# A change to a kernel

A Trainium2 kernel in Tile. Each change is traced through the code before it is run; then its result is given, and at the end why.

## The inputs

From the reference program:

~~~python
D_MODEL = 1024
BATCH = 1
SEQ = 1024
DEPTH = 1
DA_HEADS = 4
DA_HEAD_DIM = 64
DA_Q_BLOCK = 128
SW_HEADS = 8
SW_KV_HEADS = 2
SW_HEAD_DIM = 64
SW_WINDOW = 128
D_FF = 2816
CONV_WIDTH = 3
EPS = 1e-6
NEG_INF = -1e30
N_BRANCHES = 2
DA_QK_WIDTH = DA_HEADS * 2 * DA_HEAD_DIM
DA_V_WIDTH = DA_HEADS * 2 * DA_HEAD_DIM
SW_Q_WIDTH = SW_HEADS * SW_HEAD_DIM
SW_KV_WIDTH = SW_KV_HEADS * SW_HEAD_DIM
IN_SPLITS = (DA_QK_WIDTH, DA_QK_WIDTH, DA_V_WIDTH, SW_Q_WIDTH, SW_KV_WIDTH, SW_KV_WIDTH, D_MODEL, D_MODEL)
IN_COLS = 3 * DA_QK_WIDTH + SW_Q_WIDTH + 2 * SW_KV_WIDTH + N_BRANCHES * D_MODEL
kernel_name = "hybrid_diffattn_swa_sinks_convffn"
_drawn_inputs = setup_inputs
def setup_inputs(seed: int = 0) -> dict:
    key = jax.random.key(seed)
    ks = jax.random.split(key, 18)
    f32 = jnp.float32
    nrm = lambda k, shape, s: jax.random.normal(k, shape, f32) * s
    return {
        "x": nrm(ks[0], (BATCH, SEQ, D_MODEL), 1.0),
        "norm_mix_w": 1.0 + nrm(ks[1], (DEPTH, D_MODEL), 0.02),
        "w_in": nrm(ks[2], (DEPTH, D_MODEL, IN_COLS), D_MODEL ** -0.5),
        "lambda_q1": nrm(ks[3], (DEPTH, DA_HEAD_DIM), 0.1),
        "lambda_k1": nrm(ks[4], (DEPTH, DA_HEAD_DIM), 0.1),
        "lambda_q2": nrm(ks[5], (DEPTH, DA_HEAD_DIM), 0.1),
        "lambda_k2": nrm(ks[6], (DEPTH, DA_HEAD_DIM), 0.1),
        "subln_w": 1.0 + nrm(ks[7], (DEPTH, 2 * DA_HEAD_DIM), 0.02),
        "sinks": nrm(ks[8], (DEPTH, SW_HEADS), 0.5),
        "w_br_da": nrm(ks[9], (DEPTH, DA_V_WIDTH, D_MODEL), DA_V_WIDTH ** -0.5),
        "w_br_sw": nrm(ks[10], (DEPTH, SW_Q_WIDTH, D_MODEL), SW_Q_WIDTH ** -0.5),
        "w_mix_out": nrm(ks[11], (DEPTH, D_MODEL, D_MODEL), D_MODEL ** -0.5),
        "norm_ffn_w": 1.0 + nrm(ks[12], (DEPTH, D_MODEL), 0.02),
        "w_up": nrm(ks[13], (DEPTH, D_MODEL, 2 * D_FF), D_MODEL ** -0.5),
        "conv_w": nrm(ks[14], (DEPTH, CONV_WIDTH, 2 * D_FF), CONV_WIDTH ** -0.5),
        "conv_b": nrm(ks[15], (DEPTH, 2 * D_FF), 0.02),
        "w_down": nrm(ks[16], (DEPTH, D_FF, D_MODEL), D_FF ** -0.5),
        "norm_final_w": 1.0 + nrm(ks[17], (D_MODEL,), 0.02),
    }
def setup_inputs(seed=0):
    import zlib
    import numpy as np
    out = dict(_drawn_inputs(seed))
    spreads = {}
    factors = {'norm_mix_w': 3.219,
     'lambda_q1': 4.548,
     'lambda_k1': 3.298,
     'lambda_q2': 64.0,
     'subln_w': 6.116,
     'sinks': 32.133,
     'norm_ffn_w': 4.194,
     'conv_b': 4.136,
     'norm_final_w': 8.241}
    for name, (base, spread) in spreads.items():
        noise = np.random.default_rng([zlib.crc32(name.encode()), seed]).standard_normal(out[name].shape)
        drawn = base * np.exp(spread * noise) if base else spread * noise
        out[name] = __import__('jax').numpy.asarray(drawn.astype(out[name].dtype))
    for name, factor in factors.items():
        out[name] = (out[name] * factor).astype(out[name].dtype)
    return out
~~~

## The kernel

This version passes the check below. Parts that the changes do not touch are left out, as marked.

~~~python
import math
from contextlib import ExitStack, nullcontext
import numpy as np
import concourse.bass as bass
import concourse.tile as tile
from concourse import mybir
from concourse.masks import make_identity
F32 = mybir.dt.float32
F32R = mybir.dt.float32r
AF = mybir.ActivationFunctionType
ALU = mybir.AluOpType
PSUM = bass.MemoryType.PSUM
DRAM = bass.MemoryType.DRAM
P = 128
D = 1024
T = 1024
KC = D // P
NB = T // P
H2 = 512
DFF = 2816
NF = DFF // P
EPS = 1e-6
RAW = 3
HP, HPB, HR = 7, 13, 11
STORE = (1, 6)
DEFER = (2, 4)
HK = NF // 2
CUTS = ((0, 6), (6, 11))
LPAD, RPAD = 480, 480
LAM_INIT = 0.2
STAGES = ("P1", "P2", "P5", "P6", "P3", "P7", "P4")
HALVES = ((2,), (0, 0, 0, 0, 1, 0, 1, 0), (0, 0, 0, 0, 1, 0, 1, 0), (0, 0, 0, 0, 1, 0, 1, 0), (0, 0, 0, 1, 1, 0, 1, 0), (1, 0, 1, 0, 1, 0, 1, 0), (0, 0, 1, 0, 1, 0, 1, 0), (4,))
NEGMASK = 1e30
C_NM, C_NF, C_NO, C_CB, C_CW, C_SUB, C_QS, C_SINK, C_LAM = 0, 8, 16, 24, 68, 200, 201, 205, 213
NVEC = C_LAM + 256
class Trunk:
    def __init__(self, tc, ins, out):
        self.tc, self.nc = tc, tc.nc
        (self.xT, self.w_in, self.w_br, self.w_mix, self.w_up, self.w_dn,
         self.vecs_d, self.bias_d) = ins
        self.out = out
        self.uid = 0
        self.stores = []
        self.uw = None
        self.front = None
        self.hs, self.defer, self.late = {}, [], []
    def name(self, s):
        self.uid += 1
        return f"{s}_{self.uid}"
    def tl(self, pool, shape, tag, dt=F32, **kw):
        return pool.tile(shape, dt, tag=tag, name=self.name(tag), **kw)
    def next_w(self, n=2):
        self.ahead(n)
        return self.wq.pop(0)
    def ahead(self, n):
        while len(self.wq) < n and self.wsrc and (self.wsrc[0][1] != "pair" or self.uw):
            src, nk, *eng = self.wsrc.pop(0)
            if nk == "pair":
                first, skip = eng or (False, 0)
                self.wq.append(self.split_pair(*self.sum_pair(src, first), skip))
            else:
                self.wq.append(self.load_w(src, nk, *eng))
        for i in range(min(2, len(self.wsrc)) if self.deep else 0):
            if len(self.wsrc[i]) == 2:
                self.wsrc[i] += None, None, self.load_raw(*self.wsrc[i])
    def sums_of(self):
        nc, d = self.nc, self.sd
        row = lambda m, r: self.w_dn[m].rearrange("p k c -> p (k c)")[:, r * HK * P:(r + 1) * HK * P]
        copy = lambda n, src: lambda m: nc.sync.dma_start(d[n][m], src(m))
        add = lambda n, o, r: lambda m: nc.gpsimd.dma_start(d[n][m], row(m + o, r), accum_op=ALU.add)
        for step in (copy("P5", lambda m: row(m + 4, 0)), copy("P7", lambda m: row(m + 4, 0)), add("P5", 4, 1), add("P7", 0, 0),
                     copy("P6", lambda m: d["P5"][m]), add("P6", 0, 0), copy("P3", lambda m: d["P6"][m]), add("P3", 0, 1)):
            for m in range(4):
                step(m)
                yield
    def sum_pair(self, src, first=False, idle=None):
        nc = self.nc
        g = self.tl(self.wp, [P, 2, 4, P], "raw", bufs=RAW)
        nc.sync.dma_start(g.rearrange("p a k c -> p (a k) c"), src[0])
        v = self.tl(self.wp, [P, 2, 4, P], "raw", bufs=RAW) if first and not idle else self.tl(self.uw, [P, 2, 4, P], idle or "rv", bufs=2)
        self.sync = nc.sync.dma_start(v.rearrange("p a k c -> p (a k) c"), src[1]).ins
        sa, sb = (self.tl(self.sfp[0], [P, 2, 4, P], self.sfp[1]) for _ in range(2))
        tt = nc.gpsimd.tensor_tensor
# ... lines 84 to 86 left out
        self.sum = tt(sb[:, 1], g[:, 1], sa[:, 1], ALU.subtract).ins
        return g, v, sa, sb
    def split_pair(self, g, v, sa, sb, skip=0, end=4):
        nc = self.nc
        ops = {}
        for pool, h, l, src, names in ((self.wp, "wh", "wl", g, ("A11", "A12")), (self.uw, "sh", "sl", sa, ("S1", "S2")),
# ... lines 93 to 98 left out
            if src is g:
                self.front = cast.ins, low.ins
            for i, name in enumerate(names):
                ops[name] = hi[:, i], lo[:, i]
        return ops
    def load_raw(self, src, nk):
        raw = self.tl(self.wp, [P, nk, P], "raw", bufs=RAW)
        self.nc.sync.dma_start(raw.rearrange("p (m k) c -> p m k c", m=src.shape[1]) if len(src.shape) == 4 else raw, src)
        return raw
    def load_w(self, src, nk=KC, eng=None, pool=None, raw=None):
        nc = self.nc
        if raw is None:
            raw = self.load_raw(src, nk)
        pool, h, l = pool or (self.wp, "wh", "wl")
        wh = self.tl(pool, [P, nk, P], h, F32R)
        self.hi = nc.scalar.copy(wh, raw)
        wl = self.tl(pool, [P, nk, P], l, F32R)
        self.lo = (eng or nc.vector).tensor_tensor(wl, raw, wh.bitcast(F32), ALU.subtract)
        return wh, wl
    def mm3_both(self, ps, w, act, kcs=range(KC), late=(), o=0):
        kcs = list(kcs)
        early = [k for k in kcs if k not in late]
        for ks in (early, list(late)):
            for hf in range(2):
                if ks:
                    self.mm3(ps[:, hf * H2:(hf + 1) * H2], w, act, hf, ks, ks[0] == kcs[0], ks[-1] == kcs[-1], o)
    def mm3(self, ps, w, act, half, kcs=range(KC), first=True, last=True, o=0):
        nc = self.nc
        wh, wl = w
        kcs = list(kcs)
        for n, kc in enumerate(kcs):
            ah, al = act(kc, half)
            nc.tensor.matmul(ps, wh[:, kc + o, :], ah, start=first and n == 0, stop=False)
            nc.tensor.matmul(ps, wh[:, kc + o, :], al, start=False, stop=False)
            nc.tensor.matmul(ps, wl[:, kc + o, :], ah, start=False, stop=last and n == len(kcs) - 1)
    def col_sums(self, ps, sqs, n, c0):
        for b in range(n):
            for k, sq in enumerate(sqs):
                self.nc.tensor.matmul(ps[:, c0 + b:c0 + b + 1], sq[:, b * P:(b + 1) * P], self.ones,
                                      start=k == 0, stop=k == len(sqs) - 1)
    def rstd_cols(self, ssq_ps, n, width):
        nc = self.nc
        ms = self.tl(self.st, [P, 8], "ms")
        nc.vector.tensor_scalar(ms[:, :n], ssq_ps[:, :n], 1.0 / width, EPS, ALU.mult, ALU.add)
        rs = self.tl(self.st, [P, 8], "rs", bufs=2)
        self.pow = nc.gpsimd.tensor_tensor(rs[:, :n], ms[:, :n], self.mhalf[:, :n], ALU.pow)
        return rs
    def spread(self, ps, rs, b0, n=4):
        for b in range(n):
            self.nc.tensor.transpose(ps[:, b * P:(b + 1) * P], rs[:, b0 + b:b0 + b + 1].to_broadcast([P, P]), self.ident)
    def run(self):
        nc, tc = self.nc, self.tc
        with ExitStack() as ctx:
            for side, n in (("left", LPAD), ("right", RPAD)):
                pad = ctx.enter_context(tc.tile_pool(name=f"pad_{side}", bufs=1, side=side))
                pad.tile([P, n // 4], F32, name=f"pad_{side}_t")
            self.cp = ctx.enter_context(tc.tile_pool(name="cp", bufs=1))
            self.st = ctx.enter_context(tc.tile_pool(name="st", bufs=4))
            self.dp = ctx.enter_context(tc.tile_pool(name="dp", bufs=1, space=DRAM))
            self.ident = self.cp.tile([P, P], F32, name="ident")
            make_identity(nc, self.ident)
            self.ones = self.cp.tile([P, 1], F32, name="ones")
            nc.gpsimd.memset(self.ones, 1.0)
            self.mhalf = self.cp.tile([P, 8], F32, name="mhalf")
            nc.gpsimd.memset(self.mhalf, -0.5)
            self.vecs = self.cp.tile([P, NVEC], F32, name="vecs")
            warm = self.cp.tile([P, 1], F32, name="warm")
            nc.scalar.dma_start(self.vecs[:, C_NM:C_NM + KC], self.vecs_d[:, C_NM:C_NM + KC])
            self.warm = lambda: nc.scalar.activation(warm, self.ones, AF.Exp)
            self.rstd = self.cp.tile([P, T], F32, name="rstd")
            self.gd = self.dp.tile([16, P, T], F32, name="gd")
            self.x2d = self.dp.tile([8, P, T], F32, name="x2d")
            self.hd = self.dp.tile([NF, P, T], F32, name="hd")
            self.yd = self.dp.tile([8, P, T], F32, name="yd")
            self.sd = {n: self.dp.tile([4, P, HK * P], F32, name="sd" + n) for n in ("P5", "P6", "P3", "P7")}
            self.wp = ctx.enter_context(tc.tile_pool(name="wp", bufs=2))
            self.qd = self.dp.tile([18, 2, P, T], F32, name="qd")
            self.xctx = ExitStack()
            self.xp = self.xctx.enter_context(tc.tile_pool(name="xp", bufs=1, side="right", reuse_waits="tile"))
# ... lines 178 to 180 left out
            self.psS = self.pctx.enter_context(tc.tile_pool(name="psS", bufs=2, space=PSUM, reuse_waits="tile"))
            self.psT = self.pctx.enter_context(tc.tile_pool(name="psT", bufs=2, space=PSUM, reuse_waits="tile"))
            self.psG = self.pctx.enter_context(tc.tile_pool(name="psG", bufs=2, space=PSUM, reuse_waits="tile"))
            gctx = ExitStack()
            self.gpool = gctx.enter_context(tc.tile_pool(name="gp", bufs=2, reuse_waits="tile"))
# ... lines 186 to 211 left out
    def project(self):
        nc, tc = self.nc, self.tc
        self.xh = [self.xp.tile([P, T], F32R, name=f"xh{k}") for k in range(KC)]
        self.xl = [self.xp.tile([P, T], F32R, name=f"xl{k}") for k in range(KC)]
        self.xact = lambda kc, hf: (self.xh[kc][:, hf * H2:(hf + 1) * H2], self.xl[kc][:, hf * H2:(hf + 1) * H2])
        with ExitStack() as ctx:
            e = ctx.enter_context
            psA = self.psT = e(tc.tile_pool(name="psA", bufs=8, space=PSUM, reuse_waits="tile"))
            tx = e(tc.tile_pool(name="tx", bufs=1, side="right", reuse_waits="tile"))
            self.uw = e(tc.tile_pool(name="uwa", bufs=2, reuse_waits="tile"))
            self.sfp = e(tc.tile_pool(name="sfa", bufs=2, reuse_waits="tile")), "sf"
            ts = [[[tx.tile([P, T], F32R, name=f"t{n}{p}{k}") for p in "hl"] for n in ("13", "42")] for k in range(4)]
# ... lines 224 to 228 left out
            def blocks(n, kcs):
                wh, wl = ws[n]
                for kc in kcs:
                    for hf in range(2):
                        xh, xl = self.xact(kc, hf)
                        nc.tensor.matmul(ps[n][hf], wh[:, kc, :], xh, start=kc == 0, stop=False)
                        nc.tensor.matmul(ps[n][hf], wh[:, kc, :], xl, start=False, stop=False)
                        nc.tensor.matmul(ps[n][hf], wl[:, kc, :], xh, start=False, stop=kc == rows[-1])
            def diffs(k):
                (a, a2), (b, b2) = ([xr[r][:, hf * H2:(hf + 1) * H2] for hf in range(2)] for r in (k, k + 4))
                tt = nc.vector.tensor_tensor
                tt(a, a2, a, ALU.subtract)
                tt(a2, b2, a2, ALU.subtract)
                tt(b2, b2, a, ALU.subtract)
                tt(b, b2, b, ALU.subtract)
            def parts(k):
                for n, r in enumerate((k, k + 4)):
                    self.split(*ts[k][n], xr[r])
# ... lines 247 to 253 left out
            for _ in range(8):
                nc.tensor.matmul(ps[2][1], zero[:, :P], zero, start=True, stop=True)
            def fetch(n, k0, k1, eng=None):
                src, raw = (t[:, :, k0:k1] for t in w3[n][:2])
                (eng or nc.sync).dma_start(raw, src)
            def piece(n, k0, k1):
                raw, wh, wl = (t[:, :, k0:k1] for t in w3[n][1:])
                nc.scalar.copy(wh, raw)
                nc.vector.tensor_tensor(wl, raw, wh.bitcast(F32), ALU.subtract)
            with tc.tile_pool(name="xrp", bufs=6, reuse_waits="tile") as xrp:
                def fetch_x(kc, a=0, b=T):
                    if a == 0:
                        xr[kc] = self.tl(xrp, [P, T], "xr")
                    nc.sync.dma_start(xr[kc][:, a:b], self.xT[kc, :, a:b])
                def cut(kc, a=0, b=T):
                    x = xr[kc][:, a:b]
                    nc.scalar.mul(self.xh[kc][:, a:b], x, wcol(kc))
                    nc.vector.scalar_tensor_tensor(self.xl[kc][:, a:b], x, wcol(kc), self.xh[kc][:, a:b].bitcast(F32), ALU.mult, ALU.subtract)
                def load(kc):
                    fetch_x(kc)
                    cut(kc)
                    for n in range(3):
                        blocks(n, [kc])
                def square(kc):
                    x = xr[kc]
                    if kc == rows[0]:
                        nc.scalar.activation(acc, x, AF.Square)
                    else:
                        sq = self.tl(self.sfp[0], [P, T], "sf")
                        nc.scalar.activation(sq, x, AF.Square)
                        nc.vector.tensor_tensor(acc, acc, sq, ALU.add)
                def scale(k):
                    for kc in (k, k + 4):
                        nc.scalar.mul(xr[kc], xr[kc], wcol(kc))
# ... lines 288 to 334 left out
                for k in range(1, 4):
                    if k == 3:
                        us = [self.tl(xrp, [P, T], "xr") for _ in range(3)]
                        for hf in range(2):
                            for u, hv in zip(us, ps):
                                cols = slice(hf * H2, (hf + 1) * H2)
                                nc.vector.tensor_tensor(u[:, cols], hv[hf], self.rstd[:, cols], ALU.mult)
                    scale(k)
                    diffs(k)
                    parts(k)
                pg.append(bank())
                self.mm3(pg[1], wg, self.xact, 1)
                for m, u in zip(self.plain, us):
# ... lines 348 to 354 left out
            tp = e(tc.tile_pool(name="tpa", bufs=1, reuse_waits="tile"))
            for m in self.plain[3:]:
                for hf, p in enumerate(pg):
                    g = self.tl(tp, [P, H2], ("u3", "u4")[hf])
                    nc.scalar.copy(g, p)
# ... lines 360 to 365 left out
            prods = (("P1", "A11", "B11"), ("P2", "A12", "B21"), ("P5", "S1", "T1"), ("P7", "S3", "T3"), ("P3", "S4", "B22"),
                     ("P6", "S2", "T2"), ("P4", "A22", "T4"))
            for j, ms in enumerate(self.pairs):
                w = self.next_w()
                pp = {}
# ... lines 371 to 375 left out
                for m, u in zip(ms, us):
                    if self.kind[m] == "g":
                        nc.sync.dma_start(self.gd[m - 18], u)
                    else:
                        nc.gpsimd.tensor_tensor(u, u, self.rstd, ALU.mult)
                        self.keep(m, u, (tp, "hi"))
        self.uw = None
    def recombine(self, ps, us, tp, o):
# ... lines 384 to 394 left out
        tt(c21, u3, ps["P4"], ALU.subtract)
    def keep(self, m, u, to):
        nc = self.nc
        if self.kind[m] == "v":
            nc.sync.dma_start(self.qd[m, 0], u)
            return
        hi = self.tl(to[0], [P, T], to[1], F32R)
        if self.kind[m] == "q":
            s = -0.125 * 4.0 ** (m + 1) if m < 4 else self.vecs[:, C_QS + m - 12:C_QS + m - 11]
            nc.scalar.mul(hi, u, s)
            nc.vector.scalar_tensor_tensor(u.bitcast(F32R), u, s, hi.bitcast(F32), ALU.mult, ALU.subtract)
        else:
            nc.scalar.copy(hi, u)
            nc.vector.tensor_tensor(u.bitcast(F32R), u, hi.bitcast(F32), ALU.subtract)
        nc.sync.dma_start(self.qd[m, 0], hi.bitcast(F32))
        nc.sync.dma_start(self.qd[m, 1], u)
    def attention(self):
        nc, tc = self.nc, self.tc
        with ExitStack() as ctx:
            e = ctx.enter_context
            self.ap = e(tc.tile_pool(name="ap", bufs=1, side="right", reuse_waits="tile"))
            self.fpool = e(tc.tile_pool(name="fyp", bufs=1, side="right", reuse_waits="tile"))
            ap = self.ap
            lt = self.tl(self.gpool, [P, 64], "g", bufs=2)
            ls = self.st.tile([P, 4], F32, name="ls")
# ... lines 420 to 424 left out
            self.neglam = self.cp.tile([P, 1], F32, name="neglam")
            nc.vector.tensor_tensor(self.neglam, ls[:, 3:4], ls[:, 2:3], ALU.subtract)
            nc.vector.tensor_scalar(self.neglam, self.neglam, LAM_INIT, None, ALU.subtract)
            self.nsink = self.cp.tile([P, 8], F32, name="nsink")
            nc.vector.tensor_scalar(self.nsink, self.vecs[:, C_SINK:C_SINK + 8], -1.0, None, ALU.mult)
            self.subw = self.cp.tile([P, 1], F32, name="subw")
            nc.vector.tensor_scalar(self.subw, self.vecs[:, C_SUB:C_SUB + 1], 1.0 - LAM_INIT, None, ALU.mult)
            self.bias = ap.tile([P, T + 256], F32, name="bias")
            nc.sync.dma_start(self.bias, self.bias_d)
            later = []
            st = self.q_stacks(0), self.kv_stacks(0)
# ... lines 436 to 462 left out
                st = None
                if u < 4:
                    later = self.da_norm(u, y)
            self.flush(0)
    def store(self, dst, src):
        self.stores.append((dst, src))
    def flush(self, keep):
        while len(self.stores) > keep:
            self.nc.scalar.dma_start(*self.stores.pop(0))
    def back_half(self, m, hf):
        if hf == 0:
            self.pw = self.next_w()
        ps = self.tl(self.psG, [P, H2], "g")
        self.mm3(ps, self.pw, self.xact, hf)
        g = self.tl(self.gpool, [P, H2], "g", bufs=2)
        self.nc.scalar.copy(g, ps)
        self.nc.scalar.dma_start(self.gd[m - 18, :, hf * H2:(hf + 1) * H2], g)
    def q_stacks(self, u):
        r = []
        for m in ((u,), (12, 13), (14, 15))[max(u - 3, 0)]:
            for c in range(2):
                a, b = slice(c * 64, c * 64 + 64), slice(64 - c * 64, 128 - c * 64)
                s = self.tl(self.ap, [P, T], "u", F32R, bufs=11)
                for part, to in enumerate((a, b)):
                    self.nc.sync.dma_start(s[to].bitcast(F32), self.qd[m, part, a])
                r.append(s)
        return r
    def k_stack(self, m, c):
        r = []
        for part in range(2):
            t = self.tl(self.ap, [P, T], "u", F32R, bufs=11)
            for to in range(2):
                self.nc.sync.dma_start(t[64 * to:64 * to + 64].bitcast(F32), self.qd[m, part, c * 64:c * 64 + 64])
            r.append(t)
        return r
    def kv_stacks(self, u):
        return [self.k_stack(4 + u, c) for c in range(2)] if u < 4 else self.k_stack(16, u - 4)
    def v32(self, m):
        v = self.tl(self.fpool, [P, T], "f", bufs=2)
        self.nc.sync.dma_start(v, self.qd[m, 0])
        return v
    def v_parts(self, u):
        nc = self.nc
        v32 = self.v32(8 + u)
        vh = self.tl(self.ap, [P, NB, P], "v", F32R, bufs=3)
        vl = self.tl(self.ap, [P, NB, P], "v", F32R, bufs=3)
        for b0 in (0, 4):
            ps = self.tl(self.psT, [P, 4, P], "t")
            for b in range(4):
                nc.tensor.transpose(ps[:, b, :], v32[:, (b0 + b) * P:(b0 + b + 1) * P], self.ident)
            nc.scalar.copy(vh[:, b0:b0 + 4, :], ps)
            nc.vector.tensor_tensor(vl[:, b0:b0 + 4, :], ps, vh[:, b0:b0 + 4, :].bitcast(F32), ALU.subtract)
        self.vhl = (vh, vl)
    def da_at(self, r):
        t = {}
        for g in range((2 * r + 2 + 3) // 4):
            for part in range(2):
                t[g, part] = self.tl(self.ap, [P, 4, 256], "aT", F32R, bufs=5)
        for part in range(2):
            j = 2 * r + 1
            self.nc.gpsimd.memset(t[j // 4, part][:, j % 4, 0:P].bitcast(F32), 0.0)
        return t
    def da_step(self, h, i, st, aT):
        nc, ap = self.nc, self.ap
        q, k = st
        slope = 4.0 ** -(h + 1)
        w = (i + 1) * P
        lo = P if w == 640 else 0
        cuts = ((0, 256),) if i == 0 else ((0, w),) if w <= H2 else ((0, H2 - lo), (H2 - lo, w))
        pr = []
        for c in range(2):
            sc = self.tl(self.psS, [P, T], "sc")
            qs = q[c][:, i * P:(i + 1) * P]
            for part in range(2):
                for n0, n1 in cuts:
                    nc.tensor.matmul(sc[:, lo + n0:lo + n1], qs, k[c][part][:, n0:n1], start=part == 0, stop=part == 1)
            L = self.tl(ap, [P, T], "L", bufs=4)
            s = self.tl(self.st, [P, 4], "sm", bufs=8)
            o = 896 - i * P
            nc.vector.tensor_tensor_reduce(L[:, :w], sc[:, lo:lo + w], self.bias[:, o:o + w], slope, 3e38, ALU.add, ALU.min, s[:, 0:1])
            nc.scalar.activation(L[:, :w], L[:, :w], AF.Exp, bias=s[:, 0:1], scale=-1.0, accum_out=s[:, 1:2] if c else self.s0[:, i:i + 1])
            pr.append(L)
        nc.vector.reciprocal(s[:, 2:3], s[:, 1:2])
        nc.vector.tensor_scalar(s[:, 3:4], self.s0[:, i:i + 1], s[:, 2:3], self.neglam, ALU.mult, ALU.mult)
        nc.vector.scalar_tensor_tensor(pr[0][:, :w], pr[1][:, :w], s[:, 3:4], pr[0][:, :w], ALU.mult, ALU.add)
        qo = (i % 2) * P
        for j0 in range(0, i + 1, 4):
            nj = min(4, i + 1 - j0)
            ps = self.tl(self.psT, [P, 4, P], "t")
            for j in range(nj):
                nc.tensor.transpose(ps[:, j, :], pr[0][:, (j0 + j) * P:(j0 + j + 1) * P], self.ident)
            hi, lo = aT[j0 // 4, 0], aT[j0 // 4, 1]
            nc.scalar.copy(hi[:, :nj, qo:qo + P], ps[:, :nj, :])
            nc.vector.tensor_tensor(lo[:, :nj, qo:qo + P], ps[:, :nj, :], hi[:, :nj, qo:qo + P].bitcast(F32), ALU.subtract)
    def da_av(self, h, r, aT, y):
        nc = self.nc
        vh, vl = self.vhl
        ps = self.tl(self.psT, [P, H2], "t")
        nj = 2 * r + 2
        for j in range(nj):
            hi, lo = aT[j // 4, 0][:, j % 4, :], aT[j // 4, 1][:, j % 4, :]
            nc.tensor.matmul(ps[:, :256], vh[:, j, :], hi, start=j == 0, stop=False)
            nc.tensor.matmul(ps[:, :256], vh[:, j, :], lo, start=False, stop=False)
            nc.tensor.matmul(ps[:, :256], vl[:, j, :], hi, start=False, stop=j == nj - 1)
        nc.scalar.copy(y[:, r * 256:(r + 1) * 256], ps[:, :256])
    def da_norm(self, h, y):
        nc, ap = self.nc, self.ap
        sqs, s0 = [], self.s0
        for hf in range(2):
            sqs.append(self.tl(ap, [P, H2], "sq", bufs=1))
            nc.scalar.activation(sqs[hf], y[:, hf * H2:(hf + 1) * H2], AF.Square)
            if hf == 0:
# ... lines 575 to 577 left out
        def sums():
            self.col_sums(ssq, sqs[1:], 4, 4)
            r0, t = (self.tl(self.st, [P, NB], "ms") for _ in range(2))
            nc.vector.reciprocal(r0, s0)
            nc.vector.tensor_tensor(t, r0, r0, ALU.mult)
            nc.vector.tensor_tensor(t, t, ssq[:, :NB], ALU.mult)
            rs = self.rstd_cols(t, 8, P)
            nc.gpsimd.tensor_tensor(rs, rs, r0, ALU.mult)
            box.append(rs)
        def half(hf):
            ps = self.tl(self.psT, [P, H2], "t")
            self.spread(ps, box[0], hf * 4)
            yy = y[:, hf * H2:(hf + 1) * H2]
            nc.vector.scalar_tensor_tensor(yy, yy, self.subw, ps, ALU.mult, ALU.mult)
            if hf == 1:
                self.store(self.yd[h], y)
        return [sums, lambda: half(0), lambda: half(1)]
    def sw_v(self, v32):
        nc = self.nc
        self.vsw = [self.tl(self.ap, [P, 4, 2, 2, 64], "v", F32R, bufs=3) for _ in range(2)]
        for n, t in enumerate(self.vsw):
            ps = self.tl(self.psT, [P, 4, 2, 64], "t")
            for b in range(4):
                nc.tensor.transpose(ps[:, b], v32[:, (4 * n + b) * P:(4 * n + b + 1) * P], self.ident)
            nc.scalar.copy(t[:, :, :, 0, :], ps)
            for g in range(2):
                nc.vector.tensor_tensor(t[:, :, g, 1, :], ps[:, :, g, :], t[:, :, g, 0, :].bitcast(F32), ALU.subtract)
    def sw_step(self, g, n, st):
        nc, ap = self.nc, self.ap
        q, k = st
        k0 = max(n - 1, 0) * P
        w = P if n == 0 else 256
        bo = T + (P if n == 0 else 0)
        sc = self.tl(self.psS, [P, 4, 256], "sc")
        s = self.tl(self.st, [P, 4, 4], "sw", bufs=4)
        L = self.tl(ap, [P, 4, 256], "L", bufs=4)
        for h in range(4):
            for part in range(2):
                nc.tensor.matmul(sc[:, h, :], q[h][:, n * P:(n + 1) * P], k[part][:, k0:k0 + 256], start=part == 0, stop=part == 1)
        a, at, we = (0, w, w + 1) if n == 0 else (1, 0, w)
        nc.gpsimd.tensor_copy(L[:, :, at:at + 1], self.nsink[:, 4 * g:4 * g + 4].unsqueeze(2))
        for h in range(4):
            slope, ns = 2.0 ** -(4 * g + h + 1), self.nsink[:, 4 * g + h:4 * g + h + 1]
            nc.vector.tensor_tensor_reduce(L[:, h, a:w], sc[:, h, a:w], self.bias[:, bo + a:bo + w], slope, ns, ALU.add, ALU.min, s[:, 0, h:h + 1])
        for h in range(4):
            nc.scalar.activation(L[:, h, :we], L[:, h, :we], AF.Exp, bias=s[:, 0, h:h + 1], scale=-1.0, accum_out=s[:, 2, h:h + 1])
        nc.vector.reciprocal(s[:, 3, :], s[:, 2, :])
        if n:
            nc.gpsimd.memset(L[:, :, 0:1], 0.0)
        for h in range(4):
            self.last = nc.vector.tensor_scalar(L[:, h, a:w], L[:, h, a:w], s[:, 3, h:h + 1], None, ALU.mult)
        po = self.tl(self.psT, [P, H2], "t")
        nblk = w // P
        parts = []
        for b in range(nblk):
            ps = self.tl(self.psT, [P, 4, P], "t")
            for h in range(4):
                nc.tensor.transpose(ps[:, h, :], L[:, h, b * P:(b + 1) * P], self.ident)
            pt = self.tl(ap, [P, 2, 4, P], "aT", F32R, bufs=5)
            hi, lo = pt[:, 0], pt[:, 1]
            nc.scalar.copy(hi, ps)
            nc.vector.tensor_tensor(lo, ps, hi.bitcast(F32), ALU.subtract)
            parts.append((hi, lo))
        for b, (hi, lo) in enumerate(parts):
            kb = k0 // P + b
            va = self.vsw[kb // 4][:, kb % 4, g]
            for m, pt in enumerate((hi, lo)):
                nc.tensor.matmul(po, va, pt, start=b == 0 and m == 0, stop=b == nblk - 1 and m == 1)
        t = self.tl(self.gpool, [P, 4, P], "g", bufs=2)[0:64]
        nc.scalar.copy(t, po[64:128].rearrange("p (h q) -> p h q", h=4))
        pv = po[0:64].rearrange("p (c e q) -> p c e q", c=2, e=2)
        tv = t.rearrange("p (c e) q -> p c e q", e=2)
        y = self.tl(ap, [P, 2, P], "ys", bufs=3)
        for e in range(2):
            nc.vector.tensor_tensor(y[64 * e:64 * e + 64], pv[:, :, e], tv[:, :, e], ALU.add)
        self.store(self.yd[4 + 2 * g:6 + 2 * g, :, n * P:(n + 1) * P].rearrange("c p q -> p c q"), y)
    def rest(self, gctx):
        nc, tc = self.nc, self.tc
        with ExitStack() as ctx:
            e = ctx.enter_context
            mctx = ExitStack()
            mh, ml = [], []
            with gctx, ExitStack() as bctx:
                yrp = bctx.enter_context(tc.tile_pool(name="yrp", bufs=4, reuse_waits="tile"))
                yp = bctx.enter_context(tc.tile_pool(name="yp", bufs=1, reuse_waits="tile"))
                bp = bctx.enter_context(tc.tile_pool(name="bp", bufs=2, reuse_waits="tile"))
                parts = []
                for c in range(8):
                    with tc.high_priority(200):
                        r = self.tl(yrp, [P, T], "yr")
                        nc.sync.dma_start(r, self.yd[c])
                    parts.append(self.split(*(yp.tile([P, T], F32R, name=f"y{p}{c}") for p in "hl"), r))
                    if self.back[7][0]:
# ... lines 671 to 673 left out
                mp = mctx.enter_context(tc.tile_pool(name="mp", bufs=1, side="right", reuse_waits="tile"))
                for m in range(KC):
                    w = self.next_w()
                    gs = []
                    for br in range(2):
                        g = self.tl(bp, [P, T], "gr", bufs=4)
                        nc.sync.dma_start(g, self.gd[8 * br + m])
                        i = nc.gpsimd.tensor_tensor(g, g, self.rstd, ALU.mult)
                        if m == 0:
                            tc.add_manual_dep(i.ins, self.last.ins.name, mybir.DependencyInfo(mybir.DependencyClass.Sync, mybir.DependencyReason.DATA),
                                              reason="softmax first")
                        with tc.issue_after(self.hi.ins) if br else nullcontext():
                            nc.scalar.activation(g, g, AF.Sigmoid)
                        gs.append(g)
                    ps = self.tl(self.psS, [P, T], "sc")
                    self.mm3_both(ps, w, yact[0], range(4))
                    nc.vector.tensor_tensor(gs[0], gs[0], ps, ALU.mult)
# ... lines 691 to 696 left out
                    a = mp.tile([P, T], F32R, name=f"mh{m}")
                    b = mp.tile([P, T], F32R, name=f"ml{m}")
                    nc.scalar.copy(a, gs[0])
                    nc.vector.tensor_tensor(b, gs[0], a.bitcast(F32), ALU.subtract)
                    mh.append(a)
                    ml.append(b)
            pair = self.mix(mh, ml, mctx)
            self.hidden(pair)
            self.down()
    def split(self, hi, lo, src, eng=None):
        self.nc.scalar.copy(hi, src)
        self.lo = (eng or self.nc.vector).tensor_tensor(lo, src, hi.bitcast(F32), ALU.subtract)
        return hi, lo
    def mix(self, mh, ml, mctx):
        nc, tc = self.nc, self.tc
        self.fctx = ExitStack()
        self.cpl = self.fctx.enter_context(tc.tile_pool(name="cpl", bufs=2, reuse_waits="tile"))
        self.xctx2 = ExitStack()
        xc = self.xctx2.enter_context(tc.tile_pool(name="xc", bufs=1, reuse_waits="tile"))
        self.B = {}
        xt = {(n, k, p): xc.tile([P, w], F32R, name=f"{n}_{k}{p}") for n, w in (("B11", H2), ("B21", H2), ("T13", T), ("B22", H2)) for k in range(4) for p in "hl"}
        self.sfp = self.xctx2.enter_context(tc.tile_pool(name="sfp", bufs=2, reuse_waits="tile")), "sf"
# ... lines 719 to 722 left out
        xtp = self.tctx.enter_context(tc.tile_pool(name="xtp", bufs=2, reuse_waits="tile"))
        xw = {}
        for i, m in enumerate(self.mix_order):
            x2 = self.tl(xtp, [P, T], "x2")
            nc.sync.dma_start(x2, self.xT[m])
            w = self.next_w()
            ps = self.tl(self.psS, [P, T], "sc")
            self.mm3_both(ps, w, mact, late=(KC - 1,) if i == 0 else ())
            self.flush(0)
# ... lines 732 to 737 left out
            if i == 6:
                pair = self.sum_pair(self.wsrc.pop(0)[0], True)
            if i % 2:
                self.operands(xt, xtp, xw, i // 2)
# ... lines 742 to 747 left out
        self.pctx.close()
        return pair
    def operands(self, xt, xtp, xw, k):
        tt = self.nc.vector.tensor_tensor
        (b11, b12), (b21, b22) = ([xw[kc][:, hf * H2:(hf + 1) * H2] for hf in range(2)] for kc in (k, k + 4))
        def put(name, t):
            hi, lo = self.split(xt[name, k, "h"], xt[name, k, "l"], t)
            if name == "T13":
                self.B["T1", k], self.B["T3", k] = ((hi[:, c], lo[:, c]) for c in (slice(0, H2), slice(H2, T)))
            else:
                self.B[name, k] = hi, lo
# ... lines 759 to 761 left out
        if k == 3:
            self.t42.append(xw[k + 4])
        t4, t2 = (self.t42[k][:, c] for c in (slice(0, H2), slice(H2, T)))
        tt(b11, b12, b11, ALU.subtract)
        tt(b12, b22, b12, ALU.subtract)
# ... lines 767 to 769 left out
    def product(self, ps, a, b, ks=range(4), first=True, last=True, skip=False, low=False):
        nc = self.nc
        ks = list(ks)
        ah, al = a
        todo = [(n, k, p) for n, k in enumerate(ks) for p in range(3)]
        for n, k, p in sorted(todo, key=lambda t: t[2] == 2) if low else todo:
            bh, bl = self.B[b, k]
            nc.tensor.matmul(ps, (ah, ah, al)[p][:, k, :], (bh, bl, bh)[p], start=first and n == p == 0,
                             stop=last and p == 2 and n == len(ks) - 1, skip_group_check=skip)
    def hidden(self, pair):
        nc, tc = self.nc, self.tc
        with ExitStack() as ctx:
            e = ctx.enter_context
            psF = e(tc.tile_pool(name="psF", bufs=8, space=PSUM, reuse_waits="tile"))
            self.psT = psF
            xc2 = e(tc.tile_pool(name="xc2", bufs=1, side="right", reuse_waits="tile"))
            self.uw = e(tc.tile_pool(name="uw", bufs=3, side="right", reuse_waits="tile"))
            prods = (("P1", "A11", "B11"), ("P2", "A12", "B21"), ("P5", "S1", "T1"), ("P7", "S3", "T3"),
                     ("P3", "S4", "B22"), ("P6", "S2", "T2"), ("P4", "A22", "T4"))
            with tc.high_priority(400):
                w0 = self.split_pair(*pair)
            ready = {}
            sums = self.sums_of()
            for j in range(NF):
                w, ps = ready.pop(j) if j else (w0, {})
                if j == 0:
# ... lines 796 to 798 left out
                    for k in range(4):
                        hi, lo = self.split(*(xc2.tile([P, T], F32R, name=f"T42_{k}{p}") for p in "hl"), self.t42[k])
                        self.B["T4", k], self.B["T2", k] = ((hi[:, c], lo[:, c]) for c in (slice(0, H2), slice(H2, T)))
                    self.tctx.close()
                    tp = e(tc.tile_pool(name="tp", bufs=2, side="right", reuse_waits="tile"))
                    ssq = self.tl(psF, [P, H2], "t")
                    for n, (name, a, b) in enumerate(prods[:5]):
                        self.product(ps[name], w[a], b, (3,), first=False)
                        if n == 4:
# ... lines 808 to 862 left out
    def open_down(self):
        tc = self.tc
        self.dctx = ExitStack()
        self.hrp = self.dctx.enter_context(tc.tile_pool(name="hrp", bufs=HR, reuse_waits="tile"))
        self.hp = self.dctx.enter_context(tc.tile_pool(name="hp", bufs=HP, reuse_waits="tile"))
        self.nh, self.R = 0, {}
    def raw_h(self, j, hf, tag):
        r = self.tl(self.hrp, [P, H2], tag)
        self.load = self.nc.sync.dma_start(r, self.hd[j, :, hf * H2:(hf + 1) * H2])
        return r
    def parts_h(self, src):
        h = self.tl(self.hp if self.nh % (HP + HPB) < HP else self.hpb, [P, 2, H2], "h", F32R)
        self.nh += 1
        return self.split(h[:, 0], h[:, 1], src)
    def fetch_h(self, name, k):
        o, hf, tag = {"B11": (0, 0, "ha"), "B12": (0, 1, "hb"), "B22": (HK, 1, "hc"), "B21": (HK, 0, "hc")}[name]
        self.R[name, k] = self.raw_h(o + k, hf, tag)
# ... lines 880 to 896 left out
    def glu(self, j, w, us, tp, after):
        nc = self.nc
        c = self.conv(j + w * NF, us, tp, after)
        if w == 0:
            self.c0 = c
            return
        nc.scalar.activation(self.c0, self.c0, AF.Silu)
        nc.vector.tensor_tensor(self.c0, self.c0, c, ALU.mult)
        store = lambda c0=self.c0: nc.sync.dma_start(self.hd[j], c0)
        self.late.append(store) if after is not None else store()
    def scaled(self, m, us, after=None):
        nc = self.nc
        nc.gpsimd.memset(us[:, 0:2], 0.0)
        i = (nc.vector if m % NF == 0 else nc.gpsimd).tensor_tensor(us[:, 2:], us[:, 2:], self.rstd, ALU.mult)
        if after is not None:
            self.tc.add_manual_dep(i.ins, after.ins.name, mybir.DependencyInfo(mybir.DependencyClass.Sync, mybir.DependencyReason.DATA), reason="later")
    def conv(self, m, us, tp, after=None):
# ... lines 914 to 926 left out
    def down(self):
        nc, tc = self.nc, self.tc
        with ExitStack() as ctx:
            e = ctx.enter_context
            psD = self.psD = e(tc.tile_pool(name="psD", bufs=4, space=PSUM, reuse_waits="tile"))
            xp = e(tc.tile_pool(name="x3p", bufs=1, side="right", reuse_waits="tile"))
            self.hpb = e(tc.tile_pool(name="hpb", bufs=HPB, side="right", reuse_waits="tile"))
# ... lines 934 to 936 left out
            x3 = xp.tile([P, KC, T], F32, name="x3")
# ... lines 938 to 941 left out
            def fetch(name, *ks):
                for k in ks:
                    self.fetch_h(name, k)
            def prep(c):
                for _ in range(c):
                    if preps and preps[0] not in (("P4", k) for k, _ in again):
                        stage, k = preps.pop(0)
                        self.operand(stage, k)
                        if stage == "P7":
                            again.append((k, None))
            acc = []
            def norm(m, hf, a=0, b=H2):
                if not acc:
                    acc.extend(self.tl(self.cpl, [P, 2, H2], "c") for _ in range(2))
                x = x3[:, m, hf * H2 + a:hf * H2 + b]
                sum_ = acc[0][:, hf, a:b]
                sq = sum_ if m == 0 else acc[1][:, m % 2, a:b]
                nc.scalar.activation(sq, x, AF.Square)
                if m and (m < KC - 1 or hf):
                    tt(sum_, sum_, sq, ALU.add)
                nc.scalar.mul(x, x, self.vecs[:, C_NO + m:C_NO + m + 1])
                return sq
            def product(ps, w, stage, c, start, a=0, b=H2, each=None):
                k0, k1 = CUTS[c]
                for k in range(k0, k1):
                    h, l = (t[:, a:b] for t in self.B[stage, k])
                    for i, (v, x) in enumerate(((w[0], h), (w[0], l), (w[1], h))):
                        nc.tensor.matmul(ps, v[:, k - k0, :], x, start=start and k == i == 0, stop=k == HK - 1 and i == 2, skip_group_check=True)
                    if each:
                        each(k)
            def evict(ps, m, hf, done):
                x = col(m, hf)
                tt(x, x, ps, ALU.subtract if m > 3 else ALU.add)
                if done:
                    norm(m, hf)
# ... lines 977 to 979 left out
            for k in range(11):
                loads.setdefault(8 + k // 2, []).append(("B12", k))
                loads.setdefault(14 + k // 2, []).append(("B22", k))
            for k in range(1, 6):
                loads[7 + k].insert(0, ("B11", k))
            count = {0: 3, 1: 2, 3: 1, 4: 1, 6: 2, 7: 2}
            chains, owed, tail, i = [{}, {}], [], [], 0
            for stage in STAGES:
                which, start, o, hf, done = plan[stage]
                for c in range(2):
                    for m in range(4):
# ... lines 991 to 999 left out
                        if i % 8 == 2 and i < 32:
                            r, h = ((0, 0), (4, 1), (0, 1), (4, 0))[i // 8]
                            with tc.issue_after(self.load.ins):
                                nc.sync.dma_start(x3[:, r:r + 4, h * H2:(h + 1) * H2], self.x2d[r:r + 4, :, h * H2:(h + 1) * H2].rearrange("m p t -> p m t"))
                        for l in loads.get(i, ()):
                            fetch(*l)
# ... lines 1006 to 1034 left out
                    def each(k, m=m):
                        if a and k == 9:
                            tail.pop(0)()
# ... lines 1038 to 1049 left out
                    def held(f):
                        with tc.issue_after(ev.ins):
                            f()
# ... lines 1053 to 1059 left out
    def last_norm(self, psD, sqs, x3, t0, a, b, pieces):
        nc = self.nc
        n, box = (b - a) // P, []
        def sums():
            ssq = self.tl(psD, [P, H2], "d")
            self.col_sums(ssq, sqs, n, 0)
            box.append(self.rstd_cols(ssq, n, D))
        def spread():
            ps = self.tl(psD, [P, H2], "d")
            self.spread(ps, box[0], 0, n)
            ps2 = self.tl(psD, [P, H2], "d")
            self.spread(ps2, box[0], 0, n)
            rs = self.rstd[:, t0 + a:t0 + b]
            nc.scalar.copy(rs, ps2[:, :b - a])
            box.extend((ps, rs))
        def scale(i):
            ps, rs = box[1:]
            for m0, m1, eng in pieces[i:i + 1]:
                x = x3[:, m0:m1, t0 + a:t0 + b]
                r = rs if eng is nc.gpsimd else ps[:, :b - a]
                eng.tensor_tensor(x, x, r.unsqueeze(1).to_broadcast([P, m1 - m0, b - a]), ALU.mult)
                (nc.scalar if i % 2 else nc.sync).dma_start(
                    self.out[m0:m1, :, t0 + a:t0 + b].rearrange("m p t -> p m t"), x)
        return [sums, spread] + [lambda i=i: scale(i) for i in range(len(pieces))]
def _chunks(w):
    k, n = w.shape
    return np.ascontiguousarray(w.reshape(k // P, P, n // P, P).transpose(2, 1, 0, 3))
def _cols(v):
    return np.ascontiguousarray(v.reshape(-1, P).T)
def _bias():
    p = np.arange(P, dtype=np.float32)[:, None]
    d = 896 + p - np.arange(T, dtype=np.float32)[None, :]
    da = np.where(d >= 0, d, np.float32(NEGMASK))
    d = 128 + p - np.arange(256, dtype=np.float32)[None, :]
    sw = np.where((d >= 0) & (d < 128), d, np.float32(NEGMASK))
    return np.concatenate([da, sw], 1).astype(np.float32)
def kernel(x, norm_mix_w, w_in, lambda_q1, lambda_k1, lambda_q2, lambda_k2, subln_w, sinks,
           w_br_da, w_br_sw, w_mix_out, norm_ffn_w, w_up, conv_w, conv_b, w_down, norm_final_w):
    import concourse.bacc as _bacc
    from concourse.bass_utils import run_bass_kernel_spmd as _run
    a = lambda t: np.asarray(t)
    rep = lambda v: np.broadcast_to(a(v).reshape(1, -1), (P, a(v).size))
    qs = np.empty((P, 4), np.float32)
    for h in range(8):
        qs[64 * (h % 2):64 * (h % 2) + 64, h // 2] = -0.125 * 2.0 ** (h + 1)
    cw = a(conv_w)[0].reshape(3, 2 * NF, P).transpose(2, 1, 0).reshape(P, -1)
    vecs = np.concatenate(
        [_cols(a(norm_mix_w)[0]), _cols(a(norm_ffn_w)[0]), _cols(a(norm_final_w)), _cols(a(conv_b)[0]), cw,
         a(subln_w)[0].reshape(P, 1), qs, rep(sinks), rep(lambda_q1), rep(lambda_k1), rep(lambda_q2), rep(lambda_k2)], 1)
    ins = {
        "xT": np.ascontiguousarray(a(x)[0].T).reshape(KC, P, T),
        "w_in": _chunks(a(w_in)[0]),
        "w_br": _chunks(np.concatenate([a(w_br_da)[0], a(w_br_sw)[0]], 0)),
        "w_mix": _chunks(a(w_mix_out)[0]),
        "w_up": _chunks(a(w_up)[0]),
        "w_down": _chunks(a(w_down)[0]),
        "vecs": np.ascontiguousarray(vecs),
        "bias": _bias(),
    }
    nc = _bacc.Bacc("TRN2", target_bir_lowering=False, num_devices=1, dynamic_dma_scratch_size=1024)
    arrays, args = {}, []
    for name, v in ins.items():
        arrays[f"in_{name}"] = v
        args.append(nc.dram_tensor(f"in_{name}", v.shape, mybir.dt.from_np(v.dtype), kind="ExternalInput").ap())
    out = nc.dram_tensor("out_T", (KC, P, T), F32, kind="ExternalOutput").ap()
    with tile.TileContext(nc) as tc:
        Trunk(tc, args, out).run()
    r = _run(nc, [arrays], core_ids=[0])
    got = np.asarray(r.results[0]["out_T"])
    return np.ascontiguousarray(got.reshape(D, T).T).reshape(1, T, D)
~~~

## The check

Each version is built for the chip and then run in the instruction-level simulator with its race detector on. The run must end, and the outputs must be finite and agree with the reference within bounds. A version can fail by a data race, a semaphore race, a deadlock, NaN or inf, wrong values, a read of memory that it has not written, or a refusal by the build. The simulator fills memory that was never written with NaN and refuses most reads of bytes that still belong to an earlier tile. Tile gives a tile its slot at its first write; tiles of one tag take their slots in the order in which the code first writes them, while other ready work may be reordered; a deadlock over slots is found when the kernel is built.

## Change 1, to the kernel above

~~~diff
--- before.py
+++ after.py
@@ -33,6 +33,7 @@
 NEGMASK = 1e30
 C_NM, C_NF, C_NO, C_CB, C_CW, C_SUB, C_QS, C_SINK, C_LAM = 0, 8, 16, 24, 68, 200, 201, 205, 213
 NVEC = C_LAM + 256
+TERMS = ((0, 0), (1, 0), (0, 1))
 class Trunk:
     def __init__(self, tc, ins, out):
         self.tc, self.nc = tc, tc.nc
@@ -478,14 +479,15 @@
         self.nc.scalar.copy(g, ps)
         self.nc.scalar.dma_start(self.gd[m - 18, :, hf * H2:(hf + 1) * H2], g)
     def q_stacks(self, u):
+        return [self.parts_of(m) for m in ((u,), (12, 13), (14, 15))[max(u - 3, 0)]]
+    def parts_of(self, m):
         r = []
-        for m in ((u,), (12, 13), (14, 15))[max(u - 3, 0)]:
+        for part in range(2):
+            t = self.tl(self.ap, [P, T], "u", F32R, bufs=11)
             for c in range(2):
-                a, b = slice(c * 64, c * 64 + 64), slice(64 - c * 64, 128 - c * 64)
-                s = self.tl(self.ap, [P, T], "u", F32R, bufs=11)
-                for part, to in enumerate((a, b)):
-                    self.nc.sync.dma_start(s[to].bitcast(F32), self.qd[m, part, a])
-                r.append(s)
+                a = slice(64 * c, 64 * c + 64)
+                self.nc.sync.dma_start(t[a].bitcast(F32), self.qd[m, part, a])
+            r.append(t)
         return r
     def k_stack(self, m, c):
         r = []
@@ -496,7 +498,7 @@
             r.append(t)
         return r
     def kv_stacks(self, u):
-        return [self.k_stack(4 + u, c) for c in range(2)] if u < 4 else self.k_stack(16, u - 4)
+        return self.parts_of(4 + u) if u < 4 else self.k_stack(16, u - 4)
     def v32(self, m):
         v = self.tl(self.fpool, [P, T], "f", bufs=2)
         self.nc.sync.dma_start(v, self.qd[m, 0])
@@ -530,12 +532,13 @@
         lo = P if w == 640 else 0
         cuts = ((0, 256),) if i == 0 else ((0, w),) if w <= H2 else ((0, H2 - lo), (H2 - lo, w))
         pr = []
-        for c in range(2):
-            sc = self.tl(self.psS, [P, T], "sc")
-            qs = q[c][:, i * P:(i + 1) * P]
-            for part in range(2):
-                for n0, n1 in cuts:
-                    nc.tensor.matmul(sc[:, lo + n0:lo + n1], qs, k[c][part][:, n0:n1], start=part == 0, stop=part == 1)
+        scs = [self.tl(self.psS, [P, T], "sc") for _ in range(2)]
+        for n0, n1 in cuts:
+            for n, (qp, kp) in enumerate(TERMS):
+                for c, sc in enumerate(scs):
+                    r = slice(64 * c, 64 * c + 64)
+                    nc.tensor.matmul(sc[:, lo + n0:lo + n1], q[0][qp][r, i * P:(i + 1) * P], k[kp][r, n0:n1], start=n == 0, stop=n == 2)
+        for c, sc in enumerate(scs):
             L = self.tl(ap, [P, T], "L", bufs=4)
             s = self.tl(self.st, [P, 4], "sm", bufs=8)
             o = 896 - i * P
@@ -611,9 +614,11 @@
         sc = self.tl(self.psS, [P, 4, 256], "sc")
         s = self.tl(self.st, [P, 4, 4], "sw", bufs=4)
         L = self.tl(ap, [P, 4, 256], "L", bufs=4)
-        for h in range(4):
-            for part in range(2):
-                nc.tensor.matmul(sc[:, h, :], q[h][:, n * P:(n + 1) * P], k[part][:, k0:k0 + 256], start=part == 0, stop=part == 1)
+        for pair in ((0, 3), (2, 1)):
+            for i, (qp, kp) in enumerate(TERMS):
+                for h in pair:
+                    r = slice(64 * (h % 2), 64 * (h % 2) + 64)
+                    nc.tensor.matmul(sc[:, h, :], q[h // 2][qp][r, n * P:(n + 1) * P], k[kp][r, k0:k0 + 256], start=i == 0, stop=i == 2)
         a, at, we = (0, w, w + 1) if n == 0 else (1, 0, w)
         nc.gpsimd.tensor_copy(L[:, :, at:at + 1], self.nsink[:, 4 * g:4 * g + 4].unsqueeze(2))
         for h in range(4):
~~~

### Trace

1. The diff, hunk by hunk.
- Hunk 1: adds `TERMS = ((0, 0), (1, 0), (0, 1))`, pairs (q part, k part).
- Hunk 2: `q_stacks` returns a list of `parts_of(m)`. `parts_of` makes two [128, 1024] F32R tiles of tag "u" (bufs=11), each filled by two 64-partition DMAs from `qd[m, part]`.
- Hunk 3: `kv_stacks(u)` for u < 4 returns `parts_of(4 + u)`, 2 tiles instead of 4. `k_stack(16, u - 4)` is unchanged.
- Hunk 4: `da_step` takes both "sc" tiles of `psS` (bufs=2) up front and issues K=64 matmuls, interleaved over c, three terms per cut.
- Hunk 5: `sw_step` issues K=64 matmuls into `sc` [128, 4, 256] in pair order (0, 3), (2, 1), three terms each.

2. Layout and arithmetic. Before, `q[c]` held hi and lo of rows 64c..64c+63 stacked on 128 partitions, and k held one part duplicated, so the scores were (qh+ql)(kh+kl). Now `t[a]` gets `qd[m, part, a]` for both halves, so all 128 partitions are written before any read. The terms are qh·kh, ql·kh and qh·kl. Does dropping ql·kl matter? It is a product of two rounding remainders. If float32r keeps even 11 mantissa bits (the Trainium skill does not give the count), the term is about 2^-22 of a score, near fp32 rounding. Numerically the loss is small.

3. Indices in `da_step`. `q_stacks(u)` for u < 4 gives `[parts_of(u)]`, so `q[0][qp]` is a tile. `k[kp][r, n0:n1]` is rows 64c.. of `qd[4+u, kp]`, the rows the old `k_stack(4+u, c)` copied. For c = 1 both operands start at partition 64, which matches the rule that the row tile position equals the start partition of `lhsT` and `rhs`. The output has M = 128 from partition 0. The attention loop is partly left out (lines 436 to 462); the printed callers only unpack `q, k = st`.

4. Accumulation groups in `da_step`, per `sc` tile (4 KiB per partition, 2 banks, call them A and B).
- i = 0: cut (0, 256), bank A, start at n = 0, stop at n = 2.
- i = 3: w = 512, cut (0, 512), bank A exactly.
- i = 4: w = 640, lo = 128, cuts (0, 384), (384, 640). Columns 128..512 fall in A and 512..768 in B.
- i = 7: w = 1024, cuts (0, 512), (512, 1024), A then B.
Each cut finishes its three terms before the next starts, and each lies in its own bank. No `start=True` clears the bits of an open group.

5. Row tiles in `da_step`. c = 0 is row tile 0 and c = 1 is row tile 64. They write `scs[0]` and `scs[1]`, two live tiles, which never share a bank. Within a step each bank sees one row tile, so the interleave cannot collide.

6. Slots of `psS`. Two "sc" tiles are first written in code order with bufs=2. Each needs the release of an earlier "sc" tile, whose reader is `tensor_tensor_reduce` on VectorE. That reduce needs an "L" slot (bufs=4) and an "sm" slot, both freed by work of earlier steps. The transposes of step i-1 read L tiles and need no "sc" slot. The printed lines form no cycle. Tag "u": a DA head uses 4 tiles instead of 6, and an SW group still uses 4 + 2 = 6, so the pressure on 11 slots falls or stays.

7. Indices in `sw_step`. The old `q[h]` came from m = 12 + h//2 (or 14 + h//2) and c = h%2. The new `q[h // 2][qp][r]` with r = 64(h%2).. is the same data. `k_stack` duplicates the part on both halves, so `k[kp][r]` is valid for either r. Key columns are 0..256 for n = 0 and n = 1, and 768..1024 for n = 7, all in range.

8. Banks in `sw_step`. Each head spans 256 fp32 = 1 KiB: h0 bytes 0..1023 and h1 1024..2047 in bank A, h2 and h3 in bank B. Row tile is 0 for h0 and h2, 64 for h1 and h3. The issue order:
- 1: h0, rows 0, A, start. 2: h3, rows 64, B, start.
- 3: h0, A. 4: h3, B. 5: h0, rows 0, A, stop. 6: h3, rows 64, B, stop.
- 7: h2, rows 0, B, start. 8: h1, rows 64, A, start.
- 9 to 12: h2 in B and h1 in A, alternating.
Written bits: matmul 7 clears bank B after h3 has issued its last term, and matmul 8 clears bank A after h0's last term. Only bits are cleared, the data stay, and no two groups are open in one bank. The bits give right sums.

9. Can two row tiles write one bank at once? Inside a pair they cannot: rows 0 and rows 64 go to different banks. At the boundary, matmul 6 (rows 64, bank B, all four quadrants since M = 128) is followed directly by matmul 7 (rows 0, bank B, all four quadrants). The Trainium skill, "TensorE: Matmul & The Clock Gate", states that matmuls start and end in program order, but that matmuls on different row groups run concurrently, a few ns apart. Program order therefore does not keep 7 from writing while 6 still writes. The Trainium skill, "PSUM — Partial Sum Buffer", states that different row tiles may not access one bank at the same time, that software must synchronise them, and that disjoint columns do not help. Tile gives two TensorE instructions queue order only. Both writes land in the one tile `sc`, and no manual dependency stands between them. Matmuls 5 and 8 meet the same way in bank A: rows 0, then rows 64, with no semaphore between. The order (0, 3), (2, 1) makes the pair 6, 7 adjacent. This occurs in every `sw_step`, first at g = 0, n = 0.

10. Neighbours after the scores. The next users of `sc` are the VectorE reduces, a cross-engine dependency that Tile orders by bank. The transposes and the `po` matmuls write `psT` tiles in other banks. No pool grows, so space needs no sum.

11. Weighing. Operand placement, indices, written bits, slots and numerics close on printed lines. One fault stays open: in `sw_step`, the last h3 matmul (row tile 64) and the first h2 matmul (row tile 0) write bank B of `sc` with only queue order between them, and h0 and h1 do so in bank A. It is in the instruction stream on every schedule. It is met after the DA heads, which appear clean. A build refusal of 64-row float32r operands would come earlier, but no printed line or skill statement points to one. The expected first failure is a PSUM bank conflict between row tiles, reported as a data race.

Verdict before the run: it fails with a data race (chance of passing: 27 in 100).

### Result

The version failed with a data race.

~~~text
PsumBankConflict: PSUM bank conflict (core 0): PE WRITE(sc_722_3876) and the earlier PE WRITE(sc_722_3876) both use PSUM bank 1, partitions 0-31, and nothing orders them: the earlier instruction is PE instruction #2016 and engine PE is only synchronized with PE instructions through #2003. PSUM collision: two Tensor Engine matmuls from different row tiles (stationary operands at SBUF partitions 64 and 0, tiling mode 64x128) write the same PSUM bank quadrant (partitions 0-127 and 0-127) without ordering. The PE array runs different row tiles of one tiling mode concurrently; on trn2 this is NRT error 1004 (PSUM_COLLISION) at 4 or more fp32 columns per matmul and silently wrong sums at 1-2 columns.
Prior Instruction I-3884 :  PE Matmult wait:S[DMAHW0_49]>=304 out=[dt.float32@sc_722_3876_set+768:[[1024, 128], [1, 256]]] in=[dt.float32r@u_716_3853_set+65536:[[1024, 64], [1, 256]], dt.float32r@u_713_3844_set+65536:[[1024, 64], [1, 128]]] start_tensor_calc=False stop_tensor_calc=True tile_size=(64, 128) tile_position=(64, 0) 
Current Instruction I-3885 :  PE Matmult out=[dt.float32@sc_722_3876_set+512:[[1024, 128], [1, 256]]] in=[dt.float32r@u_715_3850_set:[[1024, 64], [1, 256]], dt.float32r@u_713_3844_set:[[1024, 64], [1, 128]]] start_tensor_calc=True stop_tensor_calc=False tile_size=(64, 128) tile_position=(0, 0) 
~~~

## Trying a fix

Step 9 found this. The earlier write I-3884 (`+768`, h3, `tile_position=(64, 0)`) and the current I-3885 (`+512`, h2, `tile_position=(0, 0)`) share bank 1 unordered. Each bank of `sc` must take one row tile, so heads need placing by `h % 2`, in writer and reader alike.

~~~diff
--- before.py
+++ after.py
@@ -619,10 +619,10 @@
                 for h in pair:
                     r = slice(64 * (h % 2), 64 * (h % 2) + 64)
-                    nc.tensor.matmul(sc[:, h, :], q[h // 2][qp][r, n * P:(n + 1) * P], k[kp][r, k0:k0 + 256], start=i == 0, stop=i == 2)
+                    nc.tensor.matmul(sc[:, 2 * (h % 2) + h // 2, :], q[h // 2][qp][r, n * P:(n + 1) * P], k[kp][r, k0:k0 + 256], start=i == 0, stop=i == 2)
         a, at, we = (0, w, w + 1) if n == 0 else (1, 0, w)
         nc.gpsimd.tensor_copy(L[:, :, at:at + 1], self.nsink[:, 4 * g:4 * g + 4].unsqueeze(2))
         for h in range(4):
             slope, ns = 2.0 ** -(4 * g + h + 1), self.nsink[:, 4 * g + h:4 * g + h + 1]
-            nc.vector.tensor_tensor_reduce(L[:, h, a:w], sc[:, h, a:w], self.bias[:, bo + a:bo + w], slope, ns, ALU.add, ALU.min, s[:, 0, h:h + 1])
+            nc.vector.tensor_tensor_reduce(L[:, h, a:w], sc[:, 2 * (h % 2) + h // 2, a:w], self.bias[:, bo + a:bo + w], slope, ns, ALU.add, ALU.min, s[:, 0, h:h + 1])
         for h in range(4):
             nc.scalar.activation(L[:, h, :we], L[:, h, :we], AF.Exp, bias=s[:, 0, h:h + 1], scale=-1.0, accum_out=s[:, 2, h:h + 1])
~~~

Heads 0 and 2 (rows 0) fill the first bank, heads 1 and 3 (rows 64) the second. Each pair still spans both banks, and a group ends before the next starts in its bank. Reuse of `sc` passes through the VectorE reads. `L` keeps its head order and no space is added. The main risks are a later fault that the race hid and the value bounds without the low-by-low term. Chance of passing: 87 in 100.

The patched version passed the check.

The run confirms that placing heads by row tile passes, with every key and query term of the change kept; the patched version was not run on a chip. The patch cures the fault and adds no wait. "must take one row tile" is too strong: a wait between the two writes would also order them. The same two lines mend the first bank of `sc`, so the printed code shows no other place to mend.

## Why change 1 failed

The rule comes from the message and from the Trainium skill, "PSUM — Partial Sum Buffer": matmuls of different row tiles of one tiling mode may not write one bank quadrant at once, and software must order them. The version before the change wrote the same layout of `sc` with 128-row matmuls, a single row tile, for which queue order suffices. A chip would be harmed: at 256 columns the message and the skill page both give error 1004.

The trace in hindsight. Step 9 decided it, and the offsets in the message match the layout in step 8.

The second conflict that step 9 names, h0 against h1 in the first bank, was not reported because the run stopped earlier; the patched version does not have it. The build accepted 64-row float32r operands, which settles the doubt of step 11. The patched version keeps `TERMS` and passes, which settles step 2 for the check's bounds; step 2 itself rested on an assumed mantissa count. Steps 3 and 6, and the DA-first order in step 11, rested on the left-out attention loop.

To carry over. When a change cuts matmuls down to operands of fewer rows (64 here) at different start partitions, list the bank and row tile of each matmul in issue order, across the boundaries of loop trips too. Two row tiles that write one bank quadrant with only queue order between them can collide even on disjoint columns.
